# A change to a kernel

A Trainium2 kernel in raw Bass. Each change is traced through the code before it is run; then its result is given, and at the end why.

## The inputs

From the reference program:

~~~python
D_MODEL = 1024
BATCH = 1
SEQ = 128
DEPTH = 1
DEC_BATCH = 1
DEC_SEQ = 1024
PAST_LEN = 128
GRID_W = 64
N_DIR = 2
N_DN_HEADS = 8
DN_HEAD_DIM = 128
D_DN = N_DN_HEADS * DN_HEAD_DIM
D_RG = 1024
N_RG_BLOCKS = 8
RG_BLOCK = D_RG // N_RG_BLOCKS
D_MIX = D_DN + D_RG
CONV_W = 4
CONV_PAD_L = 2
CONV_PAD_R = CONV_W - 1 - CONV_PAD_L
CHUNK = 64
RG_C = 8.0
EPS = 1e-6
OFF_Z = 3 * D_DN
OFF_B = 4 * D_DN
OFF_A = OFF_B + N_DIR * N_DN_HEADS
OFF_RX = OFF_A + N_DIR * N_DN_HEADS
OFF_RG = OFF_RX + D_RG
D_IN = OFF_RG + D_RG
kernel_name = 'hybrid_deltanet_rglru_diffusion_step'
_drawn_inputs = setup_inputs
def setup_inputs(seed: int = 0) -> dict:
    key = jax.random.key(seed)
    ks = jax.random.split(key, 23)
    f32 = jnp.float32
    nrm = lambda k, shape, s: s * jax.random.normal(k, shape, f32)
    L = DEPTH
    dt = jnp.exp(jax.random.uniform(ks[14], (L, N_DIR, N_DN_HEADS), f32, math.log(1e-3), math.log(1e-1)))
    u = jax.random.uniform(ks[22], (L, N_DIR, D_RG), f32, 0.9, 0.999)
    log_sig = jnp.log(u) / RG_C
    return {
        'x_prompt': nrm(ks[0], (BATCH, SEQ, D_MODEL), 1.0),
        'x_sample': nrm(ks[1], (DEC_BATCH, DEC_SEQ, D_MODEL), 1.0),
        'state_delta': nrm(ks[2], (DEC_BATCH, L, N_DIR, N_DN_HEADS, DN_HEAD_DIM, DN_HEAD_DIM), 0.3),
        'state_rglru': nrm(ks[3], (DEC_BATCH, L, N_DIR, D_RG), 0.5),
        'c': nrm(ks[4], (DEC_BATCH, D_MODEL), 1.0),
        'c_ctx': nrm(ks[5], (D_MODEL,), 1.0),
        'ada_w': nrm(ks[6], (L, D_MODEL, 3 * D_MODEL), D_MODEL ** -0.5),
        'ada_b': nrm(ks[7], (L, 3 * D_MODEL), 0.02),
        'pre_norm_w': 1.0 + nrm(ks[8], (L, D_MODEL), 0.02),
        'post_norm_w': 1.0 + nrm(ks[9], (L, D_MODEL), 0.02),
        'w_in': nrm(ks[10], (L, D_MODEL, D_IN), D_MODEL ** -0.5),
        'w_out': nrm(ks[11], (L, D_MIX, D_MODEL), D_MIX ** -0.5),
        'dn_conv_w': nrm(ks[12], (L, CONV_W, 3 * D_DN), CONV_W ** -0.5),
        'dn_a_log': jnp.log(jax.random.uniform(ks[13], (L, N_DIR, N_DN_HEADS), f32, 1.0, 16.0)),
        'dn_dt_bias': dt + jnp.log(-jnp.expm1(-dt)),
        'dn_norm_w': 1.0 + nrm(ks[15], (L, DN_HEAD_DIM), 0.02),
        'rg_conv_w': nrm(ks[16], (L, CONV_W, D_RG), CONV_W ** -0.5),
        'rg_conv_b': nrm(ks[17], (L, D_RG), 0.01),
        'rg_w_r': nrm(ks[18], (L, N_DIR, N_RG_BLOCKS, RG_BLOCK, RG_BLOCK), RG_BLOCK ** -0.5),
        'rg_b_r': nrm(ks[19], (L, N_DIR, D_RG), 0.01),
        'rg_w_i': nrm(ks[20], (L, N_DIR, N_RG_BLOCKS, RG_BLOCK, RG_BLOCK), RG_BLOCK ** -0.5),
        'rg_b_i': nrm(ks[21], (L, N_DIR, D_RG), 0.01),
        'rg_lam': log_sig - jnp.log(-jnp.expm1(log_sig)),
    }
def setup_inputs(seed=0):
    import zlib
    import numpy as np
    out = dict(_drawn_inputs(seed))
    spreads = {}
    factors = {'state_delta': 4.599,
     'state_rglru': 5.957,
     'post_norm_w': 15.892,
     'dn_norm_w': 27.297,
     'rg_conv_b': 3.656,
     'rg_b_r': 44.057,
     'rg_b_i': 8.0}
    for name, (base, spread) in spreads.items():
        noise = np.random.default_rng([zlib.crc32(name.encode()), seed]).standard_normal(out[name].shape)
        drawn = base * np.exp(spread * noise) if base else spread * noise
        out[name] = __import__('jax').numpy.asarray(drawn.astype(out[name].dtype))
    for name, factor in factors.items():
        out[name] = (out[name] * factor).astype(out[name].dtype)
    return out
~~~

## The kernel

This version passes the check below. Parts that the changes do not touch are left out, as marked.

~~~python
import math
from contextlib import ExitStack
import numpy as np
import concourse.bass as bass
from concourse import mybir
ALU = mybir.AluOpType
ACT = mybir.ActivationFunctionType
AX = mybir.AxisListType
F32 = mybir.dt.float32
F32R = mybir.dt.float32r
P = 128
D = 1024
KT = D // P
HEADS = 8
NCH = 9
TOK = NCH * P
GAP = 2
TW = TOK + GAP
RAW = 2 + TW + 1
GROUPS = [(0, 386), (386, 384), (770, 384)]
DIRS = 2
INST = DIRS * NCH
OFF_B = 4 * D
OFF_RX = OFF_B + 4 * HEADS
OFF_RG = OFF_RX + D
EPS = 1e-6
MASKED = -1e30
BLK = 32
SQ = BLK * BLK
SCAN_FILLS = [6, 6, 6, 5, 5, 5, 5, 5, 5]
assert sum(SCAN_FILLS) == 2 * 3 * KT
MOD_V = 5
SEGMENTS = [[(0, 0, P), (1, P + GAP, 2 * P)], [(1, P + GAP + 2 * P, 3 * P)], [(1, P + GAP + 5 * P, 3 * P)]]
def parts_before(g, per_part):
    return per_part * sum(len(seg) for seg in SEGMENTS[:g])
def col(c):
    return 0 if c == 0 else GAP + P * c
class Count:
    def __init__(self, sem, before, per_head):
        self.sem, self.before, self.per_head = sem, before, per_head
    def at(self, head, n):
        return head * self.per_head + (self.before + n)
    def prev(self, head, n):
        return self.at(head, n - self.per_head)
    def next(self, head, n):
        return self.at(head, n + self.per_head)
class Chain:
    def __init__(self, engine, sem):
        self.engine, self.sem, self.n = engine, sem, 0
    def __call__(self, instruction):
        self.later(instruction)
        self.settle()
    def later(self, instruction):
        instruction.then_inc(self.sem, 1)
        self.n += 1
    def settle(self):
        self.engine.wait_ge(self.sem, self.n)
    def clear(self):
        self.settle()
        self.engine.sem_clear(self.sem)
        self.n = 0
def hybrid_layer(nc, x_prompt, x_sample, state_delta, state_rglru, c, c_ctx, ada_w, ada_b, pre_norm_w,
# ... lines 63 to 66 left out
    with ctx:
        def sem(name):
            return ctx.enter_context(nc.semaphore(name))
# ... lines 70 to 79 left out
        W_WORDS, OT_WORDS = 2 * HEADS * D, 2 * 2 * HEADS * P
        FIRST = sizes["hT"] + sizes["w"] + sizes["w_hi"]
        with ExitStack() as plain:
            hT, w_raw, w_hi = (plain.enter_context(nc.sbuf_tensor(n, [P, sizes[of]], kind))
                               for n, of, kind in (("hT", "hT", F32), ("w_raw", "w", F32), ("w_hi", "w_hi", F32R)))
            arena = plain.enter_context(nc.sbuf_tensor("arena", [P, total - FIRST], F32))
        with ExitStack() as split:
            hT_lo, w_lo, _, hT_hi = (split.enter_context(nc.sbuf_tensor(n, [P, sizes[of]], F32R))
                                     for n, of in (("hT_lo", "hT"), ("w_lo", "w"), ("w_gap", "w_hi"), ("hT_hi", "hT_hi")))
        with nc.sbuf_tensor("wo", [P, W_WORDS], F32) as wo:
            pass
        wo_lo, wo_hi = (ctx.enter_context(nc.sbuf_tensor(n, [P, W_WORDS], F32R)) for n in ("wo_lo", "wo_hi"))
        with nc.sbuf_tensor("ot", [P, OT_WORDS], F32) as ot:
            pass
        ot_lo, ot_hi = (ctx.enter_context(nc.sbuf_tensor(n, [P, OT_WORDS], F32R)) for n in ("ot_lo", "ot_hi"))
        at, off = {}, 0
        for name, n in sizes.items():
            at[name] = off
            off += n
        def view(name, start=0, n=None):
            n = sizes[name] - start if n is None else n
            return arena[:, at[name] - FIRST + start:at[name] - FIRST + start + n]
# ... lines 102 to 116 left out
        Z = view("Z").rearrange("p (m i) -> p m i", i=P)
        Zt = view("Zt").rearrange("p (m i) -> p m i", i=P)
        Qb = view("sub", SQ, 2 * 3 * 64).rearrange("p (b m i) -> p b m i", b=2, i=64)
        def pair_cols(t, m, odd):
            return t[:, m].rearrange("p (b t c) -> p b t c", t=2, c=BLK)[:, :, odd]
        sz, sg = view("sz"), view("sg")
        RA, RB, RC, RH = (view("rg", i * TW, TW) for i in range(4))
        rhs_v, vt, vd, S_new = (view("sub", 2 * SQ + 2 * P * i, 2 * P).rearrange("p (d v) -> p d v", d=2) for i in range(4))
        S = view("sub_tmp").rearrange("p (d v) -> p d v", d=2)
        wg = view("wg").rearrange("p (n j) -> p n j", n=4)
        ident = view("ident")
        spare = at["rg"] + 2 * TW
        def before_heads(n):
            nonlocal spare
            spare += n
            return arena[:, spare - FIRST - n:spare - FIRST]
# ... lines 133 to 135 left out
        colsA, colsB = view("colsA"), view("colsB")
# ... lines 137 to 160 left out
        B_C, B_PRE, B_CB, B_BR, B_BI, B_LAM, B_ST, B_NW, B_AB, B_ROWS = 0, 16, 24, 32, 48, 64, 80, 96, 97, 113
        base = [at["hT_hi"]]
        def early(n):
            base[0] += n
            return arena[:, base[0] - FIRST - n:base[0] - FIRST]
        adaw = early(KT * 2 * D).rearrange("p (k n) -> p k n", k=KT)
        x_in = early(NCH * D).rearrange("p (b n) -> p b n", b=NCH)
        pos_row_in, pos_col_in, row_pick = early(D // 2)[0:16, :], early(D // 2), early(D)[0:16, :]
        rowsA, rowsB = early(P), early(P)
        assert base[0] <= at["Zt"]
        square_out = view("rg", 3 * TW, D)
        base[0] = at["nmat"]
        G_rows = early(2 * TOK).rearrange("p (d t) -> p d t", d=2)
        baT = early(TW)
        N_SP = NCH * 16 + 16
        sp_y, sp_e, sp_z, sp_z2, sp_p, sp_r = (early(N_SP) for _ in range(6))
        assert base[0] <= at["sub"]
        dt_bias, a_log = small[:, 56:72], small[:, 72:88]
        mod_ab = small[:, 0:32].rearrange("p (s k) -> p s k", s=4)
        silu_c = small[:, 32:48].rearrange("p (s k) -> p s k", s=2)
        scale_sum = small[:, 88:104].rearrange("p (s k) -> p s k", s=2)
        x_ss = hc[:, 0:NCH]
        zeros = Zt[:, 0, 0:32]
        base[0] = W_WORDS
        adaw_gate = early(KT * D).rearrange("p (k n) -> p k n", k=KT)
        silu_c_late = early(16).rearrange("p (s k) -> p s k", s=2)
        assert base[0] <= at["kq"]
        gate_row = vT[0:2, 0:D]
        banks = [ctx.enter_context(nc.psum_tensor(f"bank{i}", [P, 512], F32)) for i in range(8)]
        scr_G = nc.dram_tensor("scr_G", (DIRS, HEADS, TOK), F32, kind="Internal").ap()
        scr_o = nc.dram_tensor("scr_o", (2 * HEADS, P, TOK), F32, kind="Internal").ap()
        scr_gate = nc.dram_tensor("scr_gate", (2, D), F32, kind="Internal").ap()
        scr_c = nc.dram_tensor("scr_c", (P, 16), F32, kind="Internal").ap()
        rows_in, consts_in, pos_in = sem("rows_in"), sem("consts_in"), sem("pos_in")
        ada_in = [sem(f"ada_in{k}") for k in range(KT)]
        consts_made = sem("consts_made")
        cols_turned, cols_made, silu_c_made = sem("cols_turned"), sem("cols_made"), sem("silu_c_made")
        ada_done, scale_summed, mod_made = sem("ada_done"), sem("scale_summed"), sem("mod_made")
        silu_c_stored, gate_in, gate_done, gate_row_made, gate_stored = (
            sem(n) for n in ("silu_c_stored", "gate_in", "gate_done", "gate_row_made", "gate_stored"))
        x_loaded = [sem(f"x_loaded{n}") for n in range(NCH)]
        row_pick_made, pos_row_put, pos_col_added = sem("row_pick_made"), sem("pos_row_put"), sem("pos_col_added")
        x_added, x_squared, x_meaned, x_rooted = sem("x_added"), sem("x_squared"), sem("x_meaned"), sem("x_rooted")
        x_normed, x_turned, h_made_v, h_made_a = sem("x_normed"), sem("x_turned"), sem("h_made_v"), sem("h_made_a")
        h_modded_v, h_modded_a = sem("h_modded_v"), sem("h_modded_a")
        ba_done, baT_made, ba_turned, ba_made = sem("ba_done"), sem("baT_made"), sem("ba_turned"), sem("ba_made")
        h_hi_made, h_lo_made = sem("h_hi_made"), sem("h_lo_made")
        sp_ready, sp_exped, g_made, G_summed, G_taken = sem("sp_ready"), sem("sp_exped"), sem("g_made"), sem("G_summed"), sem("G_taken")
        G_exp_in, G_exped, Grow_done, G_stored = sem("G_exp_in"), sem("G_exped"), sem("Grow_done"), sem("G_stored")
        grounds_made, c_tanh, cols_ready = sem("grounds_made"), sem("c_tanh"), sem("cols_ready")
# ... lines 211 to 287 left out
        SECTION = {"z": 3 * D, "gate": OFF_RG, "k": D, "q": 0, "v": 2 * D, "rx": OFF_RX}
        TILES = [("rx", 1), ("v", 1), ("k", 2), ("q", 2), ("z", 1), ("gate", 1)]
        w_in2, w_out2 = w_in[0], w_out[0]
        bd = bass.ds
        def w_tile(name, head):
            return w_in2[:, bd(P * (head + SECTION[name] // P) + SECTION[name] % P, P)].rearrange("(k p) n -> p k n", p=P)
        def head_tile(j, b):
            name, ahead = TILES[j]
            return w_tile(name, b + ahead)
        def proj_bank(n):
            return banks[(n + (n >= 16)) % 2]
        SCORE_BANKS = (5, 6, 7, 2, 3)
        block = ctx.enter_context(nc.Block())
        @block.sync
        def _(sp):
# ... lines 303 to 319 left out
            def load_w(slot, src):
                sp.dma_start(w_raw[:, slot], src).then_inc(w_loaded[slot].sem, 16)
            def load_ada(k):
                sp.dma_start(adaw[:, k, :], ada_w[0, k * P:(k + 1) * P, 0:2 * D]).then_inc(ada_in[k], 16)
            for k in range(6):
                load_ada(k)
# ... lines 326 to 328 left out
            load_w(0, w_tile("k", 0))
            sp.dma_start(dt_bias, dn_dt_bias.rearrange("l d h -> l (d h)").to_broadcast([P, 16])).then_inc(consts_in, 16)
            sp.dma_start(a_log, dn_a_log.rearrange("l d h -> l (d h)").to_broadcast([P, 16])).then_inc(consts_in, 16)
            sp.wait_ge(silu_c_made, 1)
            sp.dma_start(scr_c, silu_c.rearrange("p s k -> p (s k)")).then_inc(silu_c_stored, 16)
            def load_x(buf, xs, ps, tile, s):
                sp.dma_start(xs[:, buf], x_sample[0, bd(P * tile, P), :]).then_inc(s[buf], 16)
                for half in range(2):
                    sp.dma_start(ps[64 * half:64 * half + 64, buf, 0:512],
                                 pos_row[bd(2 * tile + half, 1), :].to_broadcast([64, 512])).then_inc(s[buf], 16)
            sp.wait_ge(ba_done, 1)
            load_w(1, w_tile("q", 0))
# ... lines 341 to 345 left out
            def load_rows(head):
                for d in range(DIRS):
                    sp.dma_start(g_rows[:, d], scr_G[d, bd(head, 1), :].to_broadcast([P, TOK])).then_inc(decay_in.sem, 16)
            def load_states(head):
                for d in range(DIRS):
                    sp.dma_start(S[:, d], state_delta[0, 0, d, bd(head, 1)].rearrange("a k v -> (a k) v"))\
                      .then_inc(S_in.sem, 16)
            def load_gates(head):
                for n, src in enumerate((rg_w_r[0, 0], rg_w_r[0, 1], rg_w_i[0, 0], rg_w_i[0, 1])):
                    sp.dma_start(wg[:, n], src[bd(head, 1)].rearrange("a k j -> (a k) j")).then_inc(wg_in.sem, 16)
            def load_tile(j, b):
                sp.wait_ge(projected.sem, projected.at(b, 3 * j - 3))
                load_w(j % 2, head_tile(j, b))
# ... lines 359 to 368 left out
            def loads_a(b):
                load_tile(4, b)
                load_tile(5, b)
                sp.wait_ge(unblocked.sem, unblocked.next(b, 2))
                load_states(b + 1)
            def loads(b):
                load_tile(0, b)
                load_tile(1, b)
                sp.wait_ge(gated.sem, gated.at(b, 12))
                load_gates(b + 1)
                sp.wait_ge(Q_done.sem, Q_done.at(b, 12))
                load_rows(b + 1)
                load_tile(2, b)
                load_tile(3, b)
                loads_a(b)
# ... lines 384 to 390 left out
            sp.dma_start(silu_c_late.rearrange("p s k -> p (s k)"), scr_c).then_inc(gate_in, 16)
            sp.dma_start(gate_row, ada_b[0:1, 2 * D:].to_broadcast([2, D])).then_inc(gate_in, 16)
            for q in range(2):
                sp.dma_start(adaw_gate[:, 4 * q:4 * q + 4, :],
# ... lines 395 to 403 left out
            def load_o(buf, tile):
                sp.dma_start(ot[:, buf].rearrange("p (k t) -> p k t", k=16),
                             scr_o[:, :, bd(P * tile, P)].rearrange("k p t -> p k t")).then_inc(ot_in[buf], 16)
# ... lines 407 to 409 left out
            for s in range(2):
                sp.dma_start(gate_post[:, s], scr_gate[s:s + 1, :].to_broadcast([P, D])).then_inc(post_in, 16)
            sp.dma_start(post_b, post_norm_w.to_broadcast([P, D])).then_inc(post_in, 16)
            for half in range(2):
                sp.dma_start(pos_col_res[64 * half:64 * half + 64, :], pos_col).then_inc(post_in, 16)
# ... lines 415 to 422 left out
            def store_y(buf, tile):
                sp.dma_start(y_sample[0, bd(P * tile, P), :], y_out[:, buf]).then_inc(y_stored[buf], 16)
# ... lines 425 to 442 left out
        def _(gp):
# ... lines 444 to 451 left out
                                 pattern=[[-1, P]], channel_multiplier=1))
            own(gp.memset(ones, 1.0))
            own(gp.memset(view("mask32"), 0.0))
            for d in range(DIRS):
                for b in range(2):
                    r = 2 * b + 1 - d
                    own(gp.memset(mask32[BLK * r:BLK * r + BLK, d, b:b + 1], 1.0))
            own(gp.memset(mask64[64:P, 0:1], 1.0))
            own(gp.memset(mask64[0:64, 1:2], 1.0))
            own(gp.memset(zeros, 0.0))
            gp.memset(hT[:, :, P:P + GAP], 0.0).then_inc(consts_made, 1)
            gp.wait_ge(pos_in, 48)
            for n in range(1, NCH):
                gp.wait_ge(x_loaded[n], 16)
                gp.tensor_tensor(x_in[:, n, 512:], x_in[:, n, 512:], pos_col_in, ALU.add).then_inc(pos_col_added, 1)
            gp.wait_ge(x_turned, 2 * NCH)
            own(gp.memset(sub[0], 0.0))
            gp.wait_ge(pos_col_added, NCH - 1)
            gp.memset(Z, 0.0).then_inc(grounds_made, 1)
            gp.wait_ge(ada_done, 1)
            gp.memset(raw[:, :, 0:2], 0.0).then_inc(raw_cleared, 1)
            gp.memset(raw[:, :, RAW - 1:], 0.0).then_inc(raw_cleared, 1)
            gp.wait_ge(cols_ready, 1)
            rows = Zt.rearrange("p (d c) i -> p d c i", d=2)
            chv = {n: cols[n].rearrange("p c (d h) -> p h d c", d=2) for n in ("cum", "eG", "gl")}
            runs = [(0, 0, P), (P, P + GAP, TOK - P)]
            def head_col(n, to, head):
                gp.tensor_copy(hcv[to], chv[n][:, bd(head, 1)].rearrange("p a d c -> p (a d) c")).then_inc(head_cols_made.sem, 1)
            def masks(b):
                gp.wait_ge(decay_in.sem, decay_in.next(b, 2) * 16)
                head_col("cum", "ncum", b + 1)
                for d in range(DIRS):
                    s = 1 if d == 0 else -1
                    gp.affine_select(out=rows[:, d], in_=rows[:, d], compare_op=ALU.is_ge, fill=MASKED, base=0,
                                     pattern=[[0, NCH], [s, P]], channel_multiplier=-s).then_inc(masked.sem, 1)
            def phase_a(b):
                head_col("eG", "negeG", b + 1)
                head_col("gl", "gl", b + 1)
                gp.tensor_copy(rg_cols, rg_tab[:, :, bd(b + 1, 1)].rearrange("p n a -> p (n a)")).then_inc(head_cols_made.sem, 1)
                gp.wait_ge(decay_exped.sem, decay_exped.next(b, INST))
                own(gp.tensor_tensor(clear_mark, ident[:, 0:1], ident[:, 0:1], ALU.mult))
                gp.memset(Zt, 0.0).then_inc(Zt_cleared.sem, 1)
            def stores(b):
                gp.wait_ge(S_made.sem, S_made.at(b, 2))
                gp.dma_start(new_delta[0, 0, :, bd(b, 1)].rearrange("d a k v -> k (d a) v"), S_new)\
                  .then_inc(prompt_S_stored.sem, 16)
            def store_rg(b):
                gp.wait_ge(rg_out_made.sem, rg_out_made.at(b, 2))
                for a, t, n in runs:
                    gp.dma_start(scr_o[bd(b + HEADS, 1), :, a:a + n].rearrange("a p t -> (a p) t"), RH[:, t:t + n])\
                      .then_inc(rg_stored.sem, 16)
            def store_oz(b):
                gp.wait_ge(oz_made.sem, oz_made.at(b, 4))
                gp.dma_start(scr_o[bd(b, 1)].rearrange("a p t -> (a p) t"), oz).then_inc(oz_stored.sem, 16)
# ... lines 506 to 525 left out
            def residual(buf, n):
                gp.wait_ge(xr_in[buf], n)
                for half, add in enumerate((pos_row_res[:, buf], pos_col_res)):
                    cc = slice(512 * half, 512 * half + 512)
                    gp.tensor_tensor(x_res[:, buf, cc], x_res[:, buf, cc], add, ALU.add).then_inc(xr_added, 1)
# ... lines 531 to 534 left out
        def _(pe):
            pe.wait_ge(consts_made, 1)
            pe.wait_ge(rows_in, 16 * 12)
            pe.transpose(banks[6][:, 0:P], rowsA, ident).then_inc(cols_turned, 1)
            pe.transpose(banks[7][:, 0:B_ROWS], rowsB[0:B_ROWS, :], ident[0:B_ROWS, 0:B_ROWS]).then_inc(cols_turned, 1)
            def put_pos_row(n):
                if n >= 3:
                    pe.wait_ge(x_added, n - 2)
                pe.matmul(banks[1 + n % 2][:, :], row_pick[:, P * (n - 1):P * n], pos_row_in, start=True, stop=True)\
                  .then_inc(pos_row_put, 1)
            def turn_x(n):
                pe.wait_ge(x_normed, n + 1)
                for half in range(2):
                    if n >= 2:
                        pe.wait_ge((h_made_v, h_made_a)[half], n - 1)
                    for k in range(4):
                        mm = pe.transpose(banks[4 + 2 * (n % 2) + half][:, P * k:P * k + P],
                                          x_in[:, n, P * (4 * half + k):P * (4 * half + k) + P], ident)
                    mm.then_inc(x_turned, 1)
            def ada_columns(k):
                pe.wait_ge(ada_in[k], 16)
                if k == 0:
                    pe.matmul(banks[0][:, 0:32], ident, zeros, start=True, stop=False)
                for m in range(16):
                    mm = pe.matmul(banks[0][:, 2 * m:2 * m + 2], adaw[:, k, P * m:P * m + P], silu_c[:, :, k],
                                   start=False, stop=(k == KT - 1 and m == 15))
                if k == KT - 1:
                    mm.then_inc(ada_done, 1)
            pe.wait_ge(row_pick_made, 1)
            pe.wait_ge(pos_in, 48)
            put_pos_row(1)
            pe.wait_ge(silu_c_made, 1)
            for i in range(1, NCH + 2):
                if i + 1 < NCH:
                    put_pos_row(i + 1)
                if i >= 2:
                    turn_x(i - 2)
                if i >= 5:
                    ada_columns(i - 5)
            for k in range(NCH - 3, KT):
                ada_columns(k)
            def split_product(out, first, last, slot, k, cols):
                pe.matmul(out, w_hi[:, slot, k], hT_hi[:, k, cols], start=first, stop=False)
                pe.matmul(out, w_hi[:, slot, k], hT_lo[:, k, cols], start=False, stop=False)
                return pe.matmul(out, w_lo[:, slot, k], hT_hi[:, k, cols], start=False, stop=last)
            def project_ba(g):
                o, n = GROUPS[g]
                for k in range(KT):
                    pe.wait_ge(h_lo_made, KT * g + k + 1)
                    mm = split_product(banks[5 + g][:, 0:n], k == 0, k == KT - 1, 1, k, slice(o, o + n))
                if g == 2:
                    mm.then_inc(ba_done, 1)
            def project_k(g):
                o, w = GROUPS[g]
                if g == 2:
                    pe.wait_ge(proj_taken.sem, 1)
                for k in range(KT):
                    mm = split_product(banks[g % 2][:, 0:w], k == 0, k == KT - 1, 0, k, slice(o, o + w))
                mm.then_inc(projected.sem, 1)
            def project_first(tile):
                pe.wait_ge(w_lo_made.sem, tile + 2)
                for g, (o, w) in enumerate(GROUPS):
                    n = 3 * tile + g
                    if n >= 2:
                        pe.wait_ge(proj_taken.sem, n - 1)
                    for k in range(KT):
                        mm = split_product(banks[n % 2][:, 0:w], k == 0, k == KT - 1, tile % 2, k, slice(o, o + w))
                    mm.then_inc(projected.sem, 1)
# ... lines 603 to 635 left out
            for d in range(DIRS):
                pe.matmul(G_ps[:, :, 8 * d:8 * d + 8], tri[:, d], g[:, :, 8 * d:8 * d + 8], start=True, stop=True)\
                  .then_inc(G_summed, 1)
            pe.matmul(banks[4][:, 0:NCH * 16], ones, sp_e[:, 0:NCH * 16], start=True, stop=True).then_inc(G_summed, 1)
            row_banks = [[5, 6, 7], [2, 3, 4]]
            for d in range(DIRS):
# ... lines 642 to 649 left out
            project_first(3)
            def turn(src, to):
                for n, bank in enumerate(to):
                    for i in range(3):
                        ch = 3 * n + i
                        mm = pe.transpose(banks[bank][:, P * i:P * i + P], src[:, col(ch):col(ch) + P], ident)
                    mm.then_inc(turned.sem, 1)
            def turn_o(b):
                pe.wait_ge(o_normed.sem, o_normed.at(b, 1))
                for n in range(3):
                    for i in range(3):
                        mm = pe.transpose(banks[5 + n][:, P * i:P * i + P], o_tok[:, 3 * n + i], ident)
                    mm.then_inc(o_turned.sem, 1)
            def gate(i, b):
                d, of_input, (o, n) = i // 6, i % 6 // 3, GROUPS[i % 3]
                if i < 2:
                    pe.wait_ge(proj_taken.sem, proj_taken.at(b, 15 + i))
                else:
                    pe.wait_ge(gate_tanh.sem, gate_tanh.next(b, i - 1))
                pe.matmul(banks[i % 2][:, 0:n], wg[:, 2 * of_input + d], xf[:, o:o + n], start=True, stop=True)\
                  .then_inc(gated.sem, 1)
            def phase_a(b, first=False):
                pe.wait_ge(silued.sem, silued.at(b, 3))
                if first:
# ... lines 674 to 708 left out
            def joins(b, last=False):
# ... lines 710 to 740 left out
                def join64(g):
                    bank = banks[3 if g % 2 == 0 else 6]
                    pe.wait_ge(Q_taken.sem, Q_taken.at(b, 6 + g + 1))
                    pe.wait_ge(dZ_taken.sem, dZ_taken.at(b, 24 + g - 1 if g >= 2 else 24))
                    lo, hi = slice(0, 64), slice(64, P)
                    r, to = (hi, lo) if g < 3 else (lo, hi)
                    for i in range(3):
                        mm = pe.matmul(bank[to, 64 * i:64 * i + 64], Qb[:, g % 2, i], Z[:, 3 * g + i, r], start=True, stop=True)
                    mm.then_inc(dZ_done.sem, 1)
                GATE_AT = {0: (3,), 1: (4,), 2: (5,), 5: (6, 7), 6: (8,), 9: (9, 10), 10: (11,)}
# ... lines 751 to 758 left out
            def joins_gate(i, b):
                d, of_input, (o, n) = i // 6, i % 6 // 3, GROUPS[i % 3]
                if i in (3, 4):
                    pe.wait_ge(proj_taken.sem, proj_taken.prev(b, 14 + i))
                else:
                    pe.wait_ge(gate_tanh.sem, gate_tanh.at(b, i - 1))
                pe.matmul(banks[i % 2][:, 0:n], wg[:, 2 * of_input + d], xf[:, o:o + n], start=True, stop=True)\
                  .then_inc(gated.sem, 1)
            def scan(b, last=False):
                cursor = [0]
                def fill(count):
                    if not last:
                        project(cursor[0], count, b)
                    cursor[0] += count
                def gate_product(k, half):
                    mm = pe.matmul(banks[half][0:2, :], silu_c_late[:, :, k], adaw_gate[:, k, 512 * half:512 * half + 512],
                                   start=(k == 0), stop=(k == KT - 1))
                    if k == KT - 1:
                        mm.then_inc(gate_done, 1)
# ... lines 778 to 781 left out
                for step in range(NCH):
                    chunk = (step, step if step == 0 else NCH - step)
                    if step:
                        for d in range(DIRS):
# ... lines 786 to 789 left out
                            pe.matmul(banks[2 + d][:, 0:P], kT[:, col(chunk[d]):col(chunk[d]) + P], S[:, d],
                                      start=True, stop=True).then_inc(KS_done.sem, 1)
                        for d in range(DIRS):
                            pe.wait_ge(o_made.sem, o_made.at(b, 1 if step == 1 else 2 * step - 2 + d))
                            pe.matmul(banks[6 + d][:, 0:P], qT[:, col(chunk[d]):col(chunk[d]) + P], S[:, d],
                                      start=True, stop=True).then_inc(qS_done.sem, 1)
                        fill(1)
                        if last:
# ... lines 798 to 830 left out
            pe.wait_ge(rg_scanned.sem, rg_scanned.at(HEADS - 1, 6))
            pe.transpose(banks[7][0:16, 0:P], hc[:, 244:260], ident).then_inc(states_turned, 1)
            def out_tile(buf, n, first=False):
                pe.wait_ge(ot_hi_made, n + 1)
                pe.wait_ge(ot_lo_made, n + 1)
# ... lines 836 to 855 left out
        def _(act):
            own = Chain(act, a_own)
            act.wait_ge(cols_made, 2)
            act.activation(silu_c, colsB[:, 0:16].rearrange("p (s k) -> p s k", s=2), ACT.Tanh, scale=0.5).then_inc(c_tanh, 1)
            for i in range(NCH + 3):
                if i < NCH:
# ... lines 862 to 871 left out
                if i >= 3:
                    n = i - 3
                    act.wait_ge(x_turned, 2 * n + 2)
                    act.activation(hT[:, 4:8, col(n):col(n) + P],
                                   banks[5 + 2 * (n % 2)][:, :].rearrange("p (k t) -> p k t", k=4), ACT.Copy).then_inc(h_made_a, 1)
            def high_w(slot, loaded):
                act.wait_ge(w_loaded[slot].sem, loaded)
                act.activation(w_hi[:, slot], w_raw[:, slot], ACT.Copy).then_inc(w_hi_made.sem, 1)
            high_w(1, 16)
            act.wait_ge(mod_made, 2)
            act.wait_ge(h_made_a, NCH)
            act.wait_ge(h_made_v, NCH)
            act.wait_ge(consts_made, 1)
            def modulate(g, k):
                for s, o, w in SEGMENTS[g]:
                    act.activation(hT[:, k, o:o + w], hT[:, k, o:o + w], ACT.Identity, bias=mod_ab[:, 2 + s, k:k + 1],
                                   scale=mod_ab[:, s, k:k + 1]).then_inc(h_modded_a, 1)
            def high_h(g, k):
                o, w = GROUPS[g]
                if k < MOD_V:
                    act.wait_ge(h_modded_v, parts_before(g, MOD_V) + len(SEGMENTS[g]) * (k + 1))
                else:
                    act.wait_ge(h_modded_a, parts_before(g, KT - MOD_V) + len(SEGMENTS[g]) * (k - MOD_V + 1))
                act.activation(hT_hi[:, k, o:o + w], hT[:, k, o:o + w], ACT.Copy).then_inc(h_hi_made, 1)
            for g in range(len(GROUPS)):
                for k in range(KT):
# ... lines 898 to 904 left out
            def take_first(n):
                o, w = GROUPS[n % 3]
                act.wait_ge(projected.sem, n + 1)
                act.activation(raw[:, n // 3 % 2, 2 + o:2 + o + w], banks[n % 2][:, 0:w], ACT.Copy).then_inc(proj_taken.sem, 1)
            def take_projection(n, b):
                j, g = n // 3, n % 3
                o, w = GROUPS[g]
                act.wait_ge(projected.sem, projected.at(b, n + 1))
                if j < 4:
                    if g == 0:
                        act.wait_ge(conv_done.sem, conv_done.at(b, j + 1))
                    act.activation(raw[:, j % 2, 2 + o:2 + o + w], proj_bank(n)[:, 0:w], ACT.Copy).then_inc(proj_taken.sem, 1)
                else:
                    if g == 0 and j == 4:
                        act.wait_ge(oz_made.sem, oz_made.at(b, 4))
                    elif g == 0:
                        act.wait_ge(rg_out_made.sem, rg_out_made.at(b, 2))
                    act.activation((sz, sg)[j - 4][:, o:o + w], proj_bank(n)[:, 0:w], ACT.Copy).then_inc(proj_taken.sem, 1)
            act.wait_ge(raw_cleared, 2)
            take_first(0)
# ... lines 925 to 952 left out
            def square_o(chunks, b):
                for ch in chunks:
                    act.activation(o_squares[:, P * ch:P * ch + P], o_tok[:, ch], ACT.Square,
                                   accum_out=hcc["sso"][:, ch:ch + 1]).then_inc(o_squared.sem, 1)
            def take_gate(i, b):
                d, of_input, (o, n) = i // 6, i % 6 // 3, GROUPS[i % 3]
                to, bias = (RC, bi_h) if of_input else (RA, br_h)
                act.wait_ge(gated.sem, gated.at(b, i + 1))
                act.activation(to[:, o:o + n], banks[i % 2][:, 0:n], ACT.Tanh, scale=0.5, bias=bias[:, d:d + 1])\
                   .then_inc(gate_tanh.sem, 1)
            def decay_of_gate(d, b):
                act.wait_ge(gate_tanh.sem, gate_tanh.at(b, 6 * d + 3))
                act.activation(RB, RA, ACT.Tanh, scale=nc8_h[:, d:d + 1], bias=nc8_h[:, d:d + 1]).then_inc(rg_t_made.sem, 1)
                act.wait_ge(rg_t_made.sem, rg_t_made.at(b, 3 * d + 1))
                act.activation(RA, RA, ACT.Exp, scale=c8_h[:, d:d + 1], bias=c8_h[:, d:d + 1]).then_inc(rg_t_made.sem, 1)
            def decay_squared(d, b):
                act.wait_ge(rg_t_made.sem, rg_t_made.at(b, 3 * d + 2))
                act.activation(RC, RA, ACT.Square).then_inc(rg_t_made.sem, 1)
            def gain_root(d, b):
                act.wait_ge(rg_u_made.sem, rg_u_made.at(b, d + 1))
                act.activation(RB, RB, ACT.Sqrt, scale=0.25).then_inc(rg_root.sem, 1)
            def phase_a(b, first=False):
                for n in range(3):
                    act.wait_ge(turned.sem, turned.next(b, n + 1))
                    ps = banks[2 + n]
                    act.activation(ktok[:, 3 * n:3 * n + 3], ps[:, 0:3 * P].rearrange("p (c d) -> p c d", d=P),
                                   ACT.Copy).then_inc(turn_taken.sem, 1)
                    for i in range(3):
                        c1 = 3 * n + i
# ... lines 982 to 1037 left out
                for d in range(DIRS):
# ... lines 1039 to 1042 left out
                    for q in range(4):
                        r = slice(BLK * q, BLK * q + BLK)
                        act.activation(Zt[r, NCH * d:NCH * d + NCH, r], src[r, NCH * d:NCH * d + NCH, :], ACT.Copy)\
                           .then_inc(Zt_placed.sem, 1)
            def joins(b, last=False):
                def take_joined(level, g):
                    act.wait_ge(dZ_done.sem, dZ_done.at(b, 6 * level + g + 1))
# ... lines 1050 to 1055 left out
                    for to, bank, below in ((Zt, 3, g < 3), (Z, 4, g >= 3)):
                        ps = banks[bank + 3 * (g % 2)][:, 0:3 * 64].rearrange("p (m i) -> p m i", i=64)
                        for n in (0, 1):
                            r, cc = (2 * n + 1, 2 * n) if below else (2 * n, 2 * n + 1)
                            r, cc, bc = (slice(BLK * i, BLK * i + BLK) for i in (r, cc, n))
                            act.activation(to[r, m, cc], ps[r if to is Zt else bc, :, bc], ACT.Copy).then_inc(dZ_taken.sem, 1)
                act.wait_ge(rg_u_made.sem, rg_u_made.at(b, 1))
                take_gate(3, b)
# ... lines 1064 to 1090 left out
                take_joined(1, 5)
            def scan(b, last=False):
                done = [0, 0]
                for step in range(NCH):
# ... lines 1095 to 1129 left out
            def first_gate(i, b):
                o, n = GROUPS[i]
                act.wait_ge(gated.sem, gated.next(b, i + 1))
                act.activation(RA[:, o:o + n], banks[i % 2][:, 0:n], ACT.Tanh, scale=0.5, bias=br_h[:, 0:1])\
                   .then_inc(gate_tanh.sem, 1)
            def first_decay(b):
                act.wait_ge(gate_tanh.sem, gate_tanh.next(b, 3))
                act.activation(RB, RA, ACT.Tanh, scale=nc8_h[:, 0:1], bias=nc8_h[:, 0:1]).then_inc(rg_t_made.sem, 1)
                act.wait_ge(rg_t_made.sem, rg_t_made.next(b, 1))
                act.activation(RA, RA, ACT.Exp, scale=c8_h[:, 0:1], bias=c8_h[:, 0:1]).then_inc(rg_t_made.sem, 1)
                act.wait_ge(rg_t_made.sem, rg_t_made.next(b, 2))
                act.activation(RC, RA, ACT.Square).then_inc(rg_t_made.sem, 1)
# ... lines 1142 to 1150 left out
            def high_part(buf, n, loaded):
                act.wait_ge(ot_in[buf], loaded)
                if not isinstance(n, int) or n >= 2:
                    act.wait_ge(y_done, n - 1)
                act.activation(ot_hi[:, buf], ot[:, buf], ACT.Copy).then_inc(ot_hi_made, 1)
            def y_tile(buf, n):
                act.wait_ge(y_done, n + 1)
                for half in range(2):
                    if not (isinstance(n, int) and n == 0 and half == 0):
                        act.wait_ge(y_squared, 2 * n + half)
                    act.activation(y_junk[:, 512 * half:512 * half + 512], banks[2 * buf + half][:, :], ACT.Square,
                                   accum_out=y_ss[:, 4 * buf + half:4 * buf + half + 1]).then_inc(y_squared, 1)
                act.wait_ge(y_meaned, n + 1)
                act.activation(y_ss[:, 4 * buf + 2:4 * buf + 3], y_ss[:, 4 * buf + 2:4 * buf + 3], ACT.Sqrt)\
                   .then_inc(y_rooted, 1)
            act.wait_ge(oz_made.sem, oz_made.at(HEADS - 1, 4))
            for k in range(16):
                if k == 4:
                    high_part(0, 0, 16)
                act.wait_ge(w_out_in[k // 4], 16)
                act.activation(wo_hi[:, k], wo[:, k], ACT.Copy).then_inc(wo_hi_made, 1)
            act.wait_ge(gate_post_made, 2)
            high_part(1, 1, 16)
# ... lines 1174 to 1183 left out
        def _(dve):
            own = Chain(dve, v_own)
            dve.wait_ge(cols_turned, 2)
            dve.tensor_copy(colsA, banks[6][:, 0:P]).then_inc(cols_made, 1)
            dve.tensor_copy(colsB[:, 0:B_ROWS], banks[7][:, 0:B_ROWS]).then_inc(cols_made, 1)
            dve.wait_ge(c_tanh, 1)
            c_cols = colsB[:, 0:16].rearrange("p (s k) -> p s k", s=2)
            own(dve.scalar_tensor_tensor(silu_c, silu_c, 1.0, c_cols, ALU.add, ALU.mult))
            dve.tensor_scalar(silu_c, silu_c, 0.5, None, ALU.mult).then_inc(silu_c_made, 1)
            dve.tensor_copy(row_pick.rearrange("p (r q) -> p r q", q=64), ident[0:16, 0:16].unsqueeze(2).to_broadcast([16, 16, 64]))\
               .then_inc(row_pick_made, 1)
# ... lines 1195 to 1202 left out
            for i in range(NCH + 3):
# ... lines 1204 to 1215 left out
                if i >= 3:
                    n = i - 3
                    dve.wait_ge(x_turned, 2 * n + 1)
                    dve.tensor_copy(hT[:, 0:4, col(n):col(n) + P], banks[4 + 2 * (n % 2)][:, :].rearrange("p (k t) -> p k t", k=4))\
                       .then_inc(h_made_v, 1)
            def low_w(slot, made):
                dve.wait_ge(w_hi_made.sem, made)
                dve.tensor_tensor(w_lo[:, slot], w_raw[:, slot], w_hi[:, slot].bitcast(F32), ALU.subtract)\
                   .then_inc(w_lo_made.sem, 1)
            low_w(1, 1)
            dve.wait_ge(ada_done, 1)
            m_ps = banks[0][:, 0:32].rearrange("p (m s) -> p s m", s=2)
            both = lambda first: colsB[:, first:first + 8].unsqueeze(1).to_broadcast([P, 2, 8])
            dve.tensor_tensor(scale_sum, m_ps[:, :, 8:16], both(B_AB + 8), ALU.add).then_inc(scale_summed, 1)
            dve.tensor_tensor(mod_ab[:, 2:4], m_ps[:, :, 0:8], both(B_AB), ALU.add).then_inc(mod_made, 1)
            dve.wait_ge(scale_summed, 1)
            dve.tensor_tensor(mod_ab[:, 0:2], scale_sum, both(B_PRE), ALU.mult).then_inc(mod_made, 1)
            dve.wait_ge(mod_made, 2)
            dve.wait_ge(h_made_v, NCH)
            def modulate(g, k):
                for s, o, w in SEGMENTS[g]:
                    dve.tensor_scalar(hT[:, k, o:o + w], hT[:, k, o:o + w], mod_ab[:, s, k:k + 1], mod_ab[:, 2 + s, k:k + 1],
                                      ALU.mult, ALU.add).then_inc(h_modded_v, 1)
            def low_h(g, k):
                o, w = GROUPS[g]
                dve.wait_ge(h_hi_made, KT * g + k + 1)
                dve.tensor_tensor(hT_lo[:, k, o:o + w], hT[:, k, o:o + w], hT_hi[:, k, o:o + w].bitcast(F32),
                                  ALU.subtract).then_inc(h_lo_made, 1)
# ... lines 1244 to 1255 left out
            dve.wait_ge(consts_in, 32)
            dve.tensor_scalar(sp_y[:, NCH * 16:], colsB[:, B_LAM:B_LAM + 16], -1.0, None, ALU.mult).then_inc(sp_ready, 1)
            dve.wait_ge(ba_turned, 1)
            dve.tensor_copy(ba, banks[2][:, 0:NCH * 32].rearrange("p (c n) -> p c n", n=32)).then_inc(ba_made, 1)
# ... lines 1260 to 1283 left out
            def conv(j, dest, h, t):
                w = rconvw[:, t, bd(h, 1)] if j == 2 else convw[:, t, bd(h + (8, 0, 0, 16)[j], 1)]
                if t == 0 and j == 2:
                    own(dve.tensor_scalar(dest, raw[:, j % 2, 0:TW], w, colsB[:, bd(B_CB + h, 1)], ALU.mult, ALU.add))
                elif t == 0:
                    own(dve.tensor_scalar(dest, raw[:, j % 2, 0:TW], w, None, ALU.mult))
                else:
                    step = dve.scalar_tensor_tensor(dest, raw[:, j % 2, t:t + TW], w, dest, ALU.mult, ALU.add)
                    if t == 3:
                        step.then_inc(conv_done.sem, 1)
                    else:
                        own(step)
            def conv_first(j, dest):
                dve.wait_ge(proj_taken.sem, 3 * j + 3)
                for t in range(4):
                    conv(j, dest, 0, t)
# ... lines 1300 to 1325 left out
            X = sub[1].rearrange("p (a b) -> p a b", b=BLK)
# ... lines 1327 to 1357 left out
            def norm_o(b):
                dve.wait_ge(o_rooted.sem, o_rooted.at(b, 1))
                own(dve.reciprocal(hcc["rstd"], hcc["rstd"]))
                dve.tensor_tensor(o_tok, o_tok, hcc["rstd"].unsqueeze(2).to_broadcast([P, NCH, P]), ALU.mult)\
                   .then_inc(o_normed.sem, 1)
            def mean_o(b):
                dve.wait_ge(o_squared.sem, o_squared.at(b, NCH))
                dve.scalar_tensor_tensor(hcc["rstd"], hcc["sso"], 1.0 / P, hcc["epsq"], ALU.mult, ALU.add)\
                   .then_inc(o_meaned.sem, 1)
            def gate_o(b):
                for n, a, to, z0, w in ((0, 0, 0, 0, P), (0, P, P, P + GAP, 2 * P), (1, 0, 3 * P, 3 * P + GAP, 3 * P),
                                        (2, 0, 6 * P, 6 * P + GAP, 3 * P)):
                    dve.wait_ge(o_turned.sem, o_turned.at(b, n + 1))
                    dve.scalar_tensor_tensor(oz[:, to:to + w], banks[5 + n][:, a:a + w], colsB[:, B_NW:B_NW + 1],
                                             sz[:, z0:z0 + w], ALU.mult, ALU.mult).then_inc(oz_made.sem, 1)
            def phase_a(b, first=False):
                dve.wait_ge(proj_taken.sem, proj_taken.at(b, 6))
                for t in range(4):
# ... lines 1376 to 1430 left out
            def place_Z(d):
                for q in range(4):
                    r = slice(BLK * q, BLK * q + BLK)
                    dve.tensor_copy(Z[r, NCH * d:NCH * d + NCH, r], (block_in if d else block_T)[r, NCH * d:NCH * d + NCH, :])\
                       .then_inc(Z_placed.sem, 1)
            RG_AT = {0: ("u", 0), 2: ("ix", 0), 3: ("bx", 0), 4: ("scan", 0), 8: ("u", 1), 11: ("ix", 1)}
            K_TAP_AT = {5: 0, 6: 1, 7: 2, 9: 3}
# ... lines 1438 to 1468 left out
            TAPS = [[], [(1, 0)], [(1, 1)], [(1, 2)], [(1, 3)], [(2, 0)], [(2, 1)], [(2, 2)], [(2, 3)]]
# ... lines 1470 to 1577 left out
            def low_part(buf, n):
                dve.wait_ge(ot_hi_made, n + 1)
                dve.tensor_tensor(ot_lo[:, buf], ot[:, buf], ot_hi[:, buf].bitcast(F32), ALU.subtract).then_inc(ot_lo_made, 1)
# ... lines 1581 to 1598 left out
_INS = ["x_prompt", "x_sample", "state_delta", "state_rglru", "c", "c_ctx", "ada_w", "ada_b", "pre_norm_w",
        "post_norm_w", "w_in", "w_out", "dn_conv_w", "dn_a_log", "dn_dt_bias", "dn_norm_w", "rg_conv_w", "rg_conv_b",
        "rg_w_r", "rg_b_r", "rg_w_i", "rg_b_i", "rg_lam"]
_OUTS = [("y_prompt", (1, P, D)), ("y_sample", (1, TOK - P, D)), ("new_delta", (1, 1, DIRS, HEADS, P, P)),
         ("new_rglru", (1, 1, DIRS, D))]
def positions():
    quarter, width = D // 4, 64
    freqs = np.exp(np.float32(-math.log(10000.0)) * np.arange(quarter, dtype=np.float32) / np.float32(quarter))
    table = []
    for n in ((TOK - P) // width, width):
        angle = np.arange(n, dtype=np.float32)[:, None] * freqs[None]
        table.append(np.concatenate([np.sin(angle), np.cos(angle)], axis=1).astype(np.float32))
    return table
def build(nc):
    shapes = {
        "x_prompt": (1, P, D), "x_sample": (1, TOK - P, D), "state_delta": (1, 1, DIRS, HEADS, P, P),
        "state_rglru": (1, 1, DIRS, D), "c": (1, D), "c_ctx": (D,), "ada_w": (1, D, 3 * D), "ada_b": (1, 3 * D),
        "pre_norm_w": (1, D), "post_norm_w": (1, D), "w_in": (1, D, OFF_RG + D), "w_out": (1, 2 * D, D),
        "dn_conv_w": (1, 4, 3 * D), "dn_a_log": (1, DIRS, HEADS), "dn_dt_bias": (1, DIRS, HEADS), "dn_norm_w": (1, P),
        "rg_conv_w": (1, 4, D), "rg_conv_b": (1, D), "rg_w_r": (1, DIRS, HEADS, P, P), "rg_b_r": (1, DIRS, D),
        "rg_w_i": (1, DIRS, HEADS, P, P), "rg_b_i": (1, DIRS, D), "rg_lam": (1, DIRS, D)}
    args = [nc.dram_tensor(n, shapes[n], F32, kind="ExternalInput").ap() for n in _INS]
    args += [nc.dram_tensor(n, s, F32, kind="ExternalInput").ap() for n, s in (("pos_row", (16, 512)), ("pos_col", (64, 512)))]
    args += [nc.dram_tensor(n, s, F32, kind="ExternalOutput").ap() for n, s in _OUTS]
    hybrid_layer(nc, *args)
def kernel(**inputs):
    import concourse.bacc as bacc
    from concourse.bass_utils import run_bass_kernel_spmd
    nc = bacc.Bacc("TRN2", target_bir_lowering=False, num_devices=1)
    arrays = {n: np.ascontiguousarray(inputs[n]) for n in _INS}
    arrays["pos_row"], arrays["pos_col"] = positions()
    build(nc)
    got = run_bass_kernel_spmd(nc, [arrays], core_ids=[0]).results[0]
    return tuple(got[n] for n, _ in _OUTS)
~~~

## The check

Each version is built for the chip and then run in the instruction-level simulator with its race detector on. The run must end, and the outputs must be finite and agree with the reference within bounds. A version can fail by a data race, a semaphore race, a deadlock, NaN or inf, wrong values, a read of memory that it has not written, or a refusal by the build. The simulator fills memory that was never written with NaN and refuses most reads of bytes that still belong to an earlier tile.

## Change 1, to the kernel above

~~~diff
--- before.py
+++ after.py
@@ -167,6 +167,7 @@
         x_in = early(NCH * D).rearrange("p (b n) -> p b n", b=NCH)
         pos_row_in, pos_col_in, row_pick = early(D // 2)[0:16, :], early(D // 2), early(D)[0:16, :]
         rowsA, rowsB = early(P), early(P)
+        mod_row = view("Zt", 0, 512)
         assert base[0] <= at["Zt"]
         square_out = view("rg", 3 * TW, D)
         base[0] = at["nmat"]
@@ -180,7 +181,6 @@
         silu_c = small[:, 32:48].rearrange("p (s k) -> p s k", s=2)
         scale_sum = small[:, 88:104].rearrange("p (s k) -> p s k", s=2)
         x_ss = hc[:, 0:NCH]
-        zeros = Zt[:, 0, 0:32]
         base[0] = W_WORDS
         adaw_gate = early(KT * D).rearrange("p (k n) -> p k n", k=KT)
         silu_c_late = early(16).rearrange("p (s k) -> p s k", s=2)
@@ -196,6 +196,7 @@
         consts_made = sem("consts_made")
         cols_turned, cols_made, silu_c_made = sem("cols_turned"), sem("cols_made"), sem("silu_c_made")
         ada_done, scale_summed, mod_made = sem("ada_done"), sem("scale_summed"), sem("mod_made")
+        mod_row_made_v, mod_row_made_a, mod_turned = sem("mod_row_made_v"), sem("mod_row_made_a"), sem("mod_turned")
         silu_c_stored, gate_in, gate_done, gate_row_made, gate_stored = (
             sem(n) for n in ("silu_c_stored", "gate_in", "gate_done", "gate_row_made", "gate_stored"))
         x_loaded = [sem(f"x_loaded{n}") for n in range(NCH)]
@@ -458,7 +459,6 @@
                     own(gp.memset(mask32[BLK * r:BLK * r + BLK, d, b:b + 1], 1.0))
             own(gp.memset(mask64[64:P, 0:1], 1.0))
             own(gp.memset(mask64[0:64, 1:2], 1.0))
-            own(gp.memset(zeros, 0.0))
             gp.memset(hT[:, :, P:P + GAP], 0.0).then_inc(consts_made, 1)
             gp.wait_ge(pos_in, 48)
             for n in range(1, NCH):
@@ -468,7 +468,7 @@
             own(gp.memset(sub[0], 0.0))
             gp.wait_ge(pos_col_added, NCH - 1)
             gp.memset(Z, 0.0).then_inc(grounds_made, 1)
-            gp.wait_ge(ada_done, 1)
+            gp.wait_ge(ada_done, 4)
             gp.memset(raw[:, :, 0:2], 0.0).then_inc(raw_cleared, 1)
             gp.memset(raw[:, :, RAW - 1:], 0.0).then_inc(raw_cleared, 1)
             gp.wait_ge(cols_ready, 1)
@@ -551,15 +551,13 @@
                         mm = pe.transpose(banks[4 + 2 * (n % 2) + half][:, P * k:P * k + P],
                                           x_in[:, n, P * (4 * half + k):P * (4 * half + k) + P], ident)
                     mm.then_inc(x_turned, 1)
-            def ada_columns(k):
+            def ada_rows(k):
                 pe.wait_ge(ada_in[k], 16)
-                if k == 0:
-                    pe.matmul(banks[0][:, 0:32], ident, zeros, start=True, stop=False)
-                for m in range(16):
-                    mm = pe.matmul(banks[0][:, 2 * m:2 * m + 2], adaw[:, k, P * m:P * m + P], silu_c[:, :, k],
-                                   start=False, stop=(k == KT - 1 and m == 15))
-                if k == KT - 1:
-                    mm.then_inc(ada_done, 1)
+                for j in range(4):
+                    mm = pe.matmul(banks[0][32 * j:32 * j + 2, :], silu_c[:, :, k], adaw[:, k, 512 * j:512 * j + 512],
+                                   start=(k == 0), stop=(k == KT - 1))
+                    if k == KT - 1:
+                        mm.then_inc(ada_done, 1)
             pe.wait_ge(row_pick_made, 1)
             pe.wait_ge(pos_in, 48)
             put_pos_row(1)
@@ -570,9 +568,17 @@
                 if i >= 2:
                     turn_x(i - 2)
                 if i >= 5:
-                    ada_columns(i - 5)
+                    ada_rows(i - 5)
             for k in range(NCH - 3, KT):
-                ada_columns(k)
+                ada_rows(k)
+            for j in range(4):
+                pe.wait_ge(mod_row_made_v if j < 2 else mod_row_made_a, j % 2 + 1)
+                if j == 3:
+                    pe.wait_ge(h_made_v, NCH)
+                r = slice(32 * j, 32 * j + 2)
+                for m in range(4):
+                    mm = pe.transpose(banks[1 + j][:, 2 * m:2 * m + 2], mod_row[r, P * m:P * m + P], ident[r, r])
+                mm.then_inc(mod_turned, 1)
             def split_product(out, first, last, slot, k, cols):
                 pe.matmul(out, w_hi[:, slot, k], hT_hi[:, k, cols], start=first, stop=False)
                 pe.matmul(out, w_hi[:, slot, k], hT_lo[:, k, cols], start=False, stop=False)
@@ -878,7 +884,11 @@
                 act.wait_ge(w_loaded[slot].sem, loaded)
                 act.activation(w_hi[:, slot], w_raw[:, slot], ACT.Copy).then_inc(w_hi_made.sem, 1)
             high_w(1, 16)
-            act.wait_ge(mod_made, 2)
+            for j in (2, 3):
+                act.wait_ge(ada_done, j + 1)
+                r = slice(32 * j, 32 * j + 2)
+                act.activation(mod_row[r, :], banks[0][r, :], ACT.Copy).then_inc(mod_row_made_a, 1)
+            act.wait_ge(mod_made, 3)
             act.wait_ge(h_made_a, NCH)
             act.wait_ge(h_made_v, NCH)
             act.wait_ge(consts_made, 1)
@@ -1223,14 +1233,20 @@
                 dve.tensor_tensor(w_lo[:, slot], w_raw[:, slot], w_hi[:, slot].bitcast(F32), ALU.subtract)\
                    .then_inc(w_lo_made.sem, 1)
             low_w(1, 1)
-            dve.wait_ge(ada_done, 1)
-            m_ps = banks[0][:, 0:32].rearrange("p (m s) -> p s m", s=2)
-            both = lambda first: colsB[:, first:first + 8].unsqueeze(1).to_broadcast([P, 2, 8])
-            dve.tensor_tensor(scale_sum, m_ps[:, :, 8:16], both(B_AB + 8), ALU.add).then_inc(scale_summed, 1)
-            dve.tensor_tensor(mod_ab[:, 2:4], m_ps[:, :, 0:8], both(B_AB), ALU.add).then_inc(mod_made, 1)
-            dve.wait_ge(scale_summed, 1)
+            for j in (0, 1):
+                dve.wait_ge(ada_done, j + 1)
+                r = slice(32 * j, 32 * j + 2)
+                dve.tensor_copy(mod_row[r, :], banks[0][r, :]).then_inc(mod_row_made_v, 1)
+            both = lambda first, n=8: colsB[:, first:first + n].unsqueeze(1).to_broadcast([P, 2, n])
+            for j in range(4):
+                dve.wait_ge(mod_turned, j + 1)
+                turned_mod = banks[1 + j][:, 0:8].rearrange("p (m s) -> p s m", s=2)
+                to, done = (mod_ab[:, 2:4], mod_made) if j < 2 else (scale_sum, scale_summed)
+                half = slice(4 * (j % 2), 4 * (j % 2) + 4)
+                dve.tensor_tensor(to[:, :, half], turned_mod, both(B_AB + 4 * j, 4), ALU.add).then_inc(done, 1)
+            dve.wait_ge(scale_summed, 2)
             dve.tensor_tensor(mod_ab[:, 0:2], scale_sum, both(B_PRE), ALU.mult).then_inc(mod_made, 1)
-            dve.wait_ge(mod_made, 2)
+            dve.wait_ge(mod_made, 3)
             dve.wait_ge(h_made_v, NCH)
             def modulate(g, k):
                 for s, o, w in SEGMENTS[g]:
~~~

### Trace

1. The diff, hunk by hunk.
- `mod_row = view("Zt", 0, 512)` gives a name to the first 512 words of Zt. `zeros`, 32 words of Zt, and its memset go.
- Three semaphores are added: `mod_row_made_v`, `mod_row_made_a`, `mod_turned`.
- The GpSimd wait before clearing `raw` becomes `ada_done` 4.
- `ada_columns` becomes `ada_rows`: four products per k into bank 0, partitions 32j and 32j+1, 512 columns.
- PE gains 16 transposes from `mod_row` into banks 1 to 4, and four `mod_turned` increments.
- ACT copies rows for j = 2, 3 and waits for `mod_made` 3.
- DVE copies rows for j = 0, 1, adds biases from banks 1 to 4, and waits for `scale_summed` 2 and `mod_made` 3.

2. Are the new product operands legal? The stationary is `silu_c[:, :, k]`, [128, 2] with step 8. The moving operand is `adaw[:, k, 512*j:512*j+512]`, [128, 512]. The output is [2, 512] fp32, 2048 bytes, exactly one bank. Output starts are 0, 32, 64 and 96, the column tile starts that the Trainium skill's TensorE page names. PE only writes PSUM here, so each operand is in the right memory.

3. Does one group's start flag destroy another? At k = 0 each j issues `start=True`, at k = 1..7 `start=False`. Between them PE interleaves j = 0, 1, 2, 3 in one bank. The PSUM page of the Trainium skill says a clear reaches the bank × the quadrants written, and that groups in different quadrants are independent. M = 2 at 32j stays in quadrant j. The old zero seed existed because 16 groups shared quadrants; with one group per quadrant, the k = 0 product writes its own 512 columns. Removing `zeros` is covered on the printed lines, which show no other reader.

4. Can bank 0 be read while PE writes it? At k = 7, j = 0 raises `ada_done` to 1 and DVE may read partitions 0:2 while PE writes 32:34. DVE j = 1 waits for 2, ACT j = 2 for 3, ACT j = 3 for 4. Increments sit on the products, and matmuls finish in order. Every concurrent pair, DVE against ACT included, touches different quadrants, which that page states may be accessed together. Same-quadrant accesses are ordered by the semaphore. This is closed by the waits `j + 1`, provided that the checker counts conflicts by quadrant.

5. Who owns Zt at that time? The early buffers end by `assert base[0] <= at["Zt"]`, so x_in, adaw and rowsB stop before it. `square_out` is in rg and the next early set starts at nmat. Later, `g_rows` and Zt writes follow the gate computation, which needs `ba` and so the modulated h. That needs `mod_made` 3, and so all the transposes. The initial row loads are in left-out lines, but their data come through `scr_G`, produced after this stage. Only two rows per quadrant are written, and `mod_row[r, ...]` reads exactly those.

6. Transpose operands: for j = 3, input is `mod_row[96:98, 128m:128m+128]`, identity is `ident[96:98, 96:98]`, output is [128, 2]. Both SBUF operands start at 96, a legal row tile start; contraction is 2 and shapes agree. The identity block is 2 × 2 on the diagonal, so it is a true identity. Its writes precede `consts_made`, waited at the top of PE. Could two row tiles hit one bank? Output is `banks[1 + j]`, so each row tile has its own bank, and the four m of one j are the same row tile.

7. Are banks 1 to 4 free? Position rows use `banks[1 + n % 2]`: n = 7 in bank 2, n = 8 in bank 1. PE has passed `turn_x(8)`, which waits for `x_normed` 9; normalising tiles 7 and 8 follows their additions. Bank 3 has no earlier printed user. Bank 4 held `turn_x(8)` half 0, read by DVE for `h_made_v` 9, and `if j == 3: pe.wait_ge(h_made_v, NCH)` closes that.

8. Are the banks reused safely afterwards? `project_ba` writes banks 5 to 7 and needs `h_lo_made`, which follows modulation, which follows `mod_made` 3 and all DVE bank reads. `project_k` then takes banks 0 and 1, after it. Bank 0 was also released to PE by `mod_row_made_v` 2 and `mod_row_made_a` 2.

9. Does the wait order cycle? DVE finishes its x loop and `low_w(1, 1)`, copies rows at `ada_done` 1 and 2, then waits for `mod_turned` 1. PE's first group needs only `mod_row_made_v` 1, its second 2, its third `mod_row_made_a` 1, its fourth 2 and `h_made_v` 9. ACT copies follow its x loop and `high_w(1, 16)`, before its wait for `mod_made` 3. `h_made_v` 9 comes from the DVE loop, earlier than any new DVE wait. No engine waits for something behind its own block.

10. Counts: `mod_turned` ends at 4. `mod_made` rises twice for j = 0, 1 and once from the multiply, total 3, matching ACT and DVE. `scale_summed` ends at 2, and the multiply waits for 2, so the same-engine read of `scale_sum` has a wait. Each new semaphore has a single incrementing engine.

11. Are the values placed right? Column 512j + 128m + p of row s goes to bank 1+j, partition p, column 2m+s. `turned_mod` views that as [p, s, m]. j = 0 fills shift columns 0:4 with bias `B_AB`, j = 1 columns 4:8 with `B_AB + 4`; j = 2, 3 fill `scale_sum` with `B_AB + 8` and `B_AB + 12`, last column 112 = `B_ROWS` - 1. The old mapping is preserved. The DVE additions have one PSUM tensor input and one SBUF input, both at partition 0. The row copies keep source and destination at the same partitions.

12. Does adaw's space get overwritten early? GpSimd clears `raw` after `ada_done` 4, meaning all four final reads. `hT_hi` overlays adaw, but `high_h` follows `mod_made` 3 through the modulation.

13. Weighing: no step leaves a fault. The riskiest access is DVE or ACT reading bank 0 while PE writes another quadrant; the per-j `ada_done` waits with outputs at `32 * j` close it. The next is the operand start at 96, which the Trainium skill lists as legal. The forecast is a pass, with residual doubt over builder checks and left-out users of Zt.

Verdict before the run: it passes the check (chance of passing: 80 in 100).

### Result

The version passed the check. It also gave the right result on a Trainium2 chip.

## Why change 1 passed

A near version failed with a data race:

~~~text
RaceCondition: Single-core race (core 0)
WRITE(arena) without proper synchronization with prior op WRITE(arena) which is Pool instruction #29, but this WRITE is only synchronized with Pool instructions through #27.
Prior Instruction I-407 :  PL Memset wait:S[pos_col_added]>=8 out=[dt.float32@arena_set+26402:[[39854, 128], [1, 2304]]] mode=Const constant=0  update:S[grounds_made]++1
Current Instruction I-4814 : DVE TensorCopy wait:S[ada_done]>=1 out=[dt.float32@arena_set+27904:[[39854, 2], [1, 512]]] in=[dt.float32@bank0_set:[[512, 2], [1, 512]]]  update:S[mod_row_made_v]++1
~~~

From that version to this one:

~~~diff
--- before.py
+++ after.py
@@ -168,5 +168,5 @@
         pos_row_in, pos_col_in, row_pick = early(D // 2)[0:16, :], early(D // 2), early(D)[0:16, :]
         rowsA, rowsB = early(P), early(P)
-        mod_row = early(512)
+        mod_row = view("Zt", 0, 512)
         assert base[0] <= at["Zt"]
         square_out = view("rg", 3 * TW, D)
~~~

The place most likely to break is where the copied rows are put. `mod_row` is written by DVE and ACT after `ada_done`, while Pool clears work buffers nearby with `gp.memset(Z, 0.0).then_inc(grounds_made, 1)`. Neither copy loop waits for `grounds_made`.

The near version had `mod_row = early(512)`. Its message shows the Pool memset covering words 26402 to 28705 of the arena (2304 words, the size of Z: 18 blocks of 128) and the DVE copy starting at 27904. Its 512 words, 27904 to 28415, lie wholly inside that memset. The copy waited only for `ada_done`, so it was ordered with Pool only through #27, and the memset is #29. `assert base[0] <= at["Zt"]` bounds the early buffers by Zt, not Z, so it let this through.

`mod_row = view("Zt", 0, 512)` puts the rows in another named buffer, which that memset does not touch. The only earlier printed write there, `gp.memset(zeros, 0.0)`, is removed. Printed later writes to Zt, such as `gp.memset(Zt, 0.0)`, depend on gate data produced after the modulation, which waits for `mod_made` 3 and so for all transposes of `mod_row`.

The deciding rule, that two engines' writes to the same words need proper synchronization, comes from the message.

The trace in hindsight. The forecast was right. Step 5 decided it by asking who owns Zt. It showed the early buffers stop before Zt and the later Zt writes come after the transposes, but it did not consider Pool's unordered `gp.memset(Z, 0.0)`, the clear that caught the near version. Step 13 ranked the bank 0 reads as riskiest. 

Step 5 partly rested on left-out row loads, step 7 on left-out normalising lines for banks 1 and 2, and step 12 on `raw` lying over `adaw`, which the printed lines do not show. The passing run settles, for the simulator, step 4's condition about counting by quadrant and step 13's doubt about builder checks and users of Zt. The right result on the chip was observed separately.

To carry over. When a change adds a scratch view in a shared arena, check its word range against every clear or fill of the named buffers beneath it, and check that the new writer has a wait reaching that clear, or that the clear itself waits until the last use of the view is over; a bound assert on the end of the range does not show this.
